# A change to a kernel

A Trainium2 kernel in Tile. Each change is traced through the code before it is run; then its result is given, and at the end why.

## The inputs

From the reference program:

~~~python
D_MODEL = 1024
BATCH = 1
SEQ = 2048
DEPTH = 2
N_A_LAYERS = DEPTH // 2
N_B_LAYERS = DEPTH - N_A_LAYERS
SSM_EXPAND = 2
D_INNER = SSM_EXPAND * D_MODEL
SSM_HEAD_DIM = 64
SSM_HEADS = D_INNER // SSM_HEAD_DIM
SSM_GROUPS = 4
SSM_STATE = 128
CONV_WIDTH = 4
CHUNK = 256
CONV_DIM = D_INNER + 2 * SSM_GROUPS * SSM_STATE
SSM_IN_DIM = D_INNER + CONV_DIM + SSM_HEADS
MLA_HEADS = 16
QK_NOPE = 64
QK_ROPE = 32
V_HEAD = 64
Q_LORA = 384
KV_LORA = 256
ROPE_BASE = 10000.0
Q_BLOCK = 128
MLA_IN_DIM = Q_LORA + MLA_HEADS * V_HEAD
EPS = 1e-6
kernel_name = "yoco_mamba2_mla_hybrid"
~~~

The reference program's inputs, by name, type and shape:

~~~text
x: float32 [1, 2048, 1024]
positions: int32 [1, 2048]
g_pre: float32 [2, 1024]
ssm_w_in: float32 [1, 1024, 5152]
ssm_conv_w: float32 [1, 4, 3072]
ssm_conv_b: float32 [1, 3072]
ssm_dt_bias: float32 [1, 32]
ssm_A_log: float32 [1, 32]
ssm_D: float32 [1, 32]
ssm_g_out: float32 [1, 2048]
ssm_w_out: float32 [1, 2048, 1024]
kv_g_in: float32 [1024]
kv_w_down: float32 [1024, 288]
kv_g_latent: float32 [256]
kv_w_up: float32 [256, 2048]
mla_w_in: float32 [1, 1024, 1408]
mla_g_q: float32 [1, 384]
mla_w_uq: float32 [1, 384, 1536]
mla_w_out: float32 [1, 1024, 1024]
g_final: float32 [1024]
~~~

## The kernel

This version passes the check below.

~~~python
from contextlib import ExitStack
import numpy as np
import concourse.bass as bass
import concourse.tile as tile
from concourse import mybir
from concourse._compat import with_exitstack
F32 = mybir.dt.float32
F32R = mybir.dt.float32r
BF16 = mybir.dt.bfloat16
I32 = mybir.dt.int32
AF = mybir.ActivationFunctionType
ALU = mybir.AluOpType
AX = mybir.AxisListType
PSUM = bass.MemoryType.PSUM
DRAM = bass.MemoryType.DRAM
P = 128
T = 2048
D = 1024
DI = 2048
G = 4
H = 32
NH = 16
EPS = 1e-6
TB = 512
NB = T // TB
KD = D // P
NEG = -1.0e30
WRAW = 3
WSP = 7
NHT = 7
NP = 44
LAG = 20
DEPTH = 2
CREDIT = {1: ("TV",), 2: ("", "TVTV"), 3: ("", "TV", "TVTV"), 4: ("", "TV", "", "TVTVTV")}
MAGIC = 12582912.0
TWO_PI = 6.283185307179586
PI_LO = 3.1415925
INV = [
    1.0, 0.5623413324356079, 0.3162277638912201, 0.17782793939113617,
    0.10000000149011612, 0.05623413249850273, 0.03162277489900589, 0.017782794311642647,
    0.009999999776482582, 0.005623413249850273, 0.003162277629598975, 0.0017782794311642647,
    0.0010000000474974513, 0.000562341301701963, 0.0003162277571391314, 0.00017782794020604342,
]
C1, C2, C3 = 6.28125, 1.93500518798828125e-3, 3.01991598196e-7
class Net:
    def __init__(self, tc, a):
        self.tc, self.nc, self.a = tc, tc.nc, a
        self.n = 0
        self.lag = 4
    def name(self, s):
        self.n += 1
        return f"{s}_{self.n}"
    def t(self, pool, tag, shape, dt=F32, bufs=None):
        return pool.tile(shape, dt, name=self.name(tag), tag=tag, bufs=bufs)
    def mm3(self, out, l_hi, l_lo, r_hi, r_lo, start, stop):
        mm = self.nc.tensor.matmul
        mm(out, l_hi, r_hi, start=start, stop=False)
        mm(out, l_hi, r_lo, start=False, stop=False)
        mm(out, l_lo, r_hi, start=False, stop=stop)
    def split(self, hi, lo, src, scale=None):
        nc = self.nc
        if scale is None:
            nc.scalar.activation(hi, src, AF.Copy)
            nc.vector.tensor_tensor(lo, src, hi.bitcast(F32), ALU.subtract)
        else:
            nc.scalar.activation(hi, src, AF.Copy, scale=scale)
            nc.vector.scalar_tensor_tensor(lo, src, scale, hi.bitcast(F32), ALU.mult, ALU.subtract)
    def wunit(self, src, n, scale=None):
        raw = self.t(self.wp, "wraw", [P, TB], bufs=WRAW)
        self.nc.sync.dma_start(raw[:, :n], src)
        w = self.t(self.wp, "wsp", [P, 2, TB], F32R, bufs=WSP)
        self.split(w[:, 0, :n], w[:, 1, :n], raw[:, :n], scale)
        return w
    def rsqrt(self, pool, ms, n):
        v = self.nc.vector
        x = self.t(pool, "rsx", [P, 4])[:, :n]
        v.tensor_scalar(x, ms, EPS, None, ALU.add)
        b = self.t(pool, "rsb", [P, 4], I32)[:, :n]
        v.tensor_scalar(b, x.bitcast(I32), 1, None, ALU.logical_shift_right)
        y = self.t(pool, "rsy", [P, 4], bufs=6)[:, :n]
        v.tensor_scalar(y.bitcast(I32), b, -1, 0x5F3759DF, ALU.mult, ALU.add)
        for _ in range(3):
            s = self.t(pool, "rss", [P, 4])[:, :n]
            v.tensor_tensor(s, y, y, ALU.mult)
            q = self.t(pool, "rsq", [P, 4])[:, :n]
            v.scalar_tensor_tensor(q, x, -0.5, s, ALU.mult, ALU.mult)
            y2 = self.t(pool, "rsy", [P, 4], bufs=6)[:, :n]
            v.scalar_tensor_tensor(y2, q, 1.5, y, ALU.add, ALU.mult)
            y = y2
        return y
    def rows_rms(self, tiles, junk, width):
        nc = self.nc
        ms = self.t(self.sm, "ms", [P, 4])
        for i, (x, j) in enumerate(zip(tiles, junk)):
            nc.scalar.activation(j, x, AF.Square, scale=float(width) ** -0.5,
                                 accum_out=ms[:, i:i + 1])
        return self.rsqrt(self.sm, ms[:, :len(tiles)], len(tiles))
    def transposed(self, tiles, k, tag="tr"):
        ps = self.t(self.pp, tag, [P, TB])
        for i, x in enumerate(tiles):
            self.nc.tensor.transpose(ps[:, i * P:(i + 1) * P], x[:, k * P:(k + 1) * P], self.ident)
        return ps
    def constants(self, cp):
        nc, a = self.nc, self.a
        self.ident = cp.tile([P, P], F32, name="ident")
        self.triu = cp.tile([P, P], F32, name="triu")
        nc.sync.dma_start(self.ident, a["c_ident"])
        nc.sync.dma_start(self.triu, a["c_triu"])
    def mamba(self, ctx):
        tc, nc, a = self.tc, self.nc, self.a
        cp = ctx.enter_context(tc.tile_pool(name="fc", bufs=1))
        self.wp = ctx.enter_context(tc.tile_pool(name="wp", bufs=4))
        self.sp = ctx.enter_context(tc.tile_pool(name="sp", bufs=2))
        self.sm = ctx.enter_context(tc.tile_pool(name="sm", bufs=4))
        self.pp = ctx.enter_context(tc.tile_pool(name="pp", bufs=2, space=PSUM))
        self.fd = ctx.enter_context(tc.tile_pool(name="fd", bufs=2, space=DRAM))
        def const(name, shape, src):
            t = cp.tile(shape, F32, name=name)
            nc.sync.dma_start(t, src)
            return t
        self.ones = cp.tile([P, P], F32, name="ones")
        nc.vector.memset(self.ones, 1.0)
        self.g0 = const("g0", [P, KD], a["g_pre0"])
        self.go = const("go", [P, 16], a["ssm_g_out"])
        cw = const("cw", [P, 24 * 4], a["conv_w"])
        cb = const("cb", [P, 24], a["conv_b"])
        self.cw = cp.tile([P, 24 * 4], F32, name="cwh")
        self.cb = cp.tile([P, 24], F32, name="cbh")
        nc.vector.tensor_scalar(self.cw, cw, 0.5, None, ALU.mult)
        nc.vector.tensor_scalar(self.cb, cb, 0.5, None, ALU.mult)
        self.dtb = const("dtb", [P, H], a["ssm_dt_bias"].partition_broadcast(P))
        self.ea = const("ea", [P, H], a["ssm_A_log"].partition_broadcast(P))
        nc.scalar.activation(self.ea, self.ea, AF.Exp)
        self.Dsk = const("Dsk", [P, H], a["ssm_D"].partition_broadcast(P))
        self.halo = cp.tile([P, 24, 3], F32, name="halo")
        nc.vector.memset(self.halo, 0.0)
        wdt = self.t(self.wp, "wraw", [P, TB], bufs=WRAW)
        nc.sync.dma_start(wdt[:, :KD * H].rearrange("p (k c) -> p k c", k=KD),
                          a["ssm_w_in"][:, DI + 3072:].rearrange("(k p) c -> p k c", p=P))
        self.wdt = cp.tile([P, 2, KD * H], F32R, name="wdt")
        self.split(self.wdt[:, 0, :], self.wdt[:, 1, :], wdt[:, :KD * H])
        self.state = [None] * G
        self.xT, self.dtv, self.conv, self.sz, self.yT, self.rr, self.hs = {}, {}, {}, {}, {}, {}, {}
        items = [(b, g) for b in range(NB) for g in range(G)]
        for part in (self.prep(0), self.steps(0), self.xbc(0, 0), self.zgate(0, 0)):
            for _ in part:
                pass
        for n, (b, g) in enumerate(items):
            parts, total = [], 0
            if n:
                parts.append(self.outp(*items[n - 1]))
                total += 8
            if n + 1 < len(items):
                if g == G - 1:
                    parts += [self.prep(b + 1), self.steps(b + 1)]
                    total += 5
                parts += [self.xbc(*items[n + 1]), self.zgate(*items[n + 1])]
                total += 24
            scan, done, step = self.ssd(b, g), 0, 0
            for part in parts:
                for _ in part:
                    step += 1
                    while done * total < 12 * step and done < 12:
                        next(scan, None)
                        done += 1
            for _ in scan:
                pass
        for _ in self.outp(*items[-1]):
            pass
    def prep(self, b):
        nc = self.nc
        xT = [self.t(self.sp, "xT", [P, 2, TB], F32R, bufs=9) for _ in range(KD)]
        for half in range(2):
            t0 = b * TB + half * 256
            xs = [self.t(self.sp, "h", [P, D], bufs=NHT) for _ in range(2)]
            for i in range(2):
                nc.sync.dma_start(xs[i], self.a["x"][t0 + i * P:t0 + (i + 1) * P, :])
            r = self.rows_rms(xs, [self.t(self.sp, "big", [P, D], bufs=2) for _ in xs], D)
            for i in range(2):
                nc.vector.tensor_scalar(xs[i], xs[i], r[:, i:i + 1], None, ALU.mult)
            cols = slice(half * 256, half * 256 + 256)
            for k in range(KD):
                ps = self.transposed(xs, k)
                self.split(xT[k][:, 0, cols], xT[k][:, 1, cols], ps[:, :256], self.g0[:, k:k + 1])
                if k % 4 == 3:
                    yield
        self.xT[b] = xT
    def xbc(self, b, g):
        nc, w_in, xT = self.nc, self.a["ssm_w_in"], self.xT[b]
        outs = []
        for chans, tag, bufs in (([16 + g, 20 + g], "BC", 4), ([4 * g + j for j in range(4)], "xs", 8)):
            banks = [self.t(self.pp, "mm", [P, TB], bufs=4) for _ in chans]
            for k in range(KD):
                rows = slice(k * P, (k + 1) * P)
                if tag == "BC":
                    raw = self.t(self.wp, "wraw", [P, TB], bufs=WRAW)
                    both = w_in[rows, DI + DI:DI + DI + 1024].rearrange("p (n q c) -> p n q c", n=2, q=G)
                    nc.sync.dma_start(raw[:, :256].rearrange("p (n c) -> p n c", n=2),
                                      both[:, :, g, :])
                    w = self.t(self.wp, "wsp", [P, 2, TB], F32R, bufs=WSP)
                    self.split(w[:, 0, :256], w[:, 1, :256], raw[:, :256])
                else:
                    w = self.wunit(w_in[rows, DI + g * 512:DI + (g + 1) * 512], 512)
                for i in range(len(chans)):
                    s = slice(i * P, (i + 1) * P)
                    self.mm3(banks[i], w[:, 0, s], w[:, 1, s], xT[k][:, 0, :], xT[k][:, 1, :],
                             k == 0, k == KD - 1)
                yield
            for i, ch in enumerate(chans):
                raw = self.t(self.sp, "craw", [P, TB + 3], bufs=2)
                nc.gpsimd.tensor_copy(raw[:, 0:3], self.halo[:, ch, :])
                nc.scalar.activation(raw[:, 3:], banks[i], AF.Copy)
                nc.gpsimd.tensor_copy(self.halo[:, ch, :], raw[:, TB:TB + 3])
                acc = self.t(self.sp, "cacc", [P, TB], bufs=2)
                wk = [self.cw[:, 4 * ch + k:4 * ch + k + 1] for k in range(4)]
                nc.scalar.activation(acc, raw[:, 0:TB], AF.Identity, scale=wk[0], bias=self.cb[:, ch:ch + 1])
                for k in range(1, 4):
                    nc.vector.scalar_tensor_tensor(acc, raw[:, k:k + TB], wk[k], acc, ALU.mult, ALU.add)
                o = self.t(self.sp, tag, [P, TB], bufs=bufs)
                nc.scalar.activation(o, acc, AF.Tanh)
                nc.vector.scalar_tensor_tensor(o, o, 1.0, acc, ALU.add, ALU.mult)
                outs.append(o)
        self.conv[b, g] = outs
    def zgate(self, b, g):
        nc, xT = self.nc, self.xT[b]
        banks = [self.t(self.pp, "mm", [P, TB], bufs=4) for _ in range(4)]
        for k in range(KD):
            w = self.wunit(self.a["ssm_w_in"][k * P:(k + 1) * P, g * 512:(g + 1) * 512], 512)
            for i in range(4):
                s = slice(i * P, (i + 1) * P)
                self.mm3(banks[i], xT[k][:, 0, s], xT[k][:, 1, s], w[:, 0, :], w[:, 1, :],
                         k == 0, k == KD - 1)
            yield
        out = []
        for i in range(4):
            sz = self.t(self.sp, "sz", [P, TB], bufs=5)
            nc.scalar.activation(sz, banks[i], AF.Tanh, scale=0.5)
            nc.vector.scalar_tensor_tensor(sz, sz, 1.0, banks[i], ALU.add, ALU.mult)
            out.append(sz)
        self.sz[b, g] = out
    def outp(self, b, g):
        nc, a, t0 = self.nc, self.a, b * TB
        if g == 0:
            self.hs[b] = [self.t(self.sp, "h", [P, D], bufs=NHT) for _ in range(4)]
            for i in range(4):
                nc.sync.dma_start(self.hs[b][i], a["x"][t0 + i * P:t0 + (i + 1) * P, :])
        hs, yT, rr = self.hs[b], self.yT.pop((b, g)), self.rr.pop((b, g))
        for n in range(2):
            banks = [self.t(self.pp, "mm", [P, TB], bufs=4) for _ in range(4)]
            for j in range(4):
                r0 = g * 512 + j * P
                w = self.wunit(a["ssm_w_out"][r0:r0 + P, n * 512:(n + 1) * 512], 512,
                               self.go[:, 4 * g + j:4 * g + j + 1])
                for i in range(4):
                    self.mm3(banks[i], yT[i][:, 0, j, :], yT[i][:, 1, j, :], w[:, 0, :], w[:, 1, :],
                             j == 0, j == 3)
                if j < 3:
                    yield
            for i in range(4):
                hv = hs[i][:, n * 512:(n + 1) * 512]
                nc.vector.scalar_tensor_tensor(hv, banks[i], rr[:, i:i + 1], hv, ALU.mult, ALU.add)
            yield
        if g == G - 1:
            for i in range(4):
                nc.sync.dma_start(self.h_d[t0 + i * P:t0 + (i + 1) * P, :], hs[i])
                if "dbg_h" in a:
                    nc.sync.dma_start(a["dbg_h"][t0 + i * P:t0 + (i + 1) * P, :], hs[i])
    def steps(self, b):
        nc, v, xT = self.nc, self.nc.vector, self.xT[b]
        ps = self.t(self.pp, "tr", [P, TB])
        for k in range(KD):
            h = slice(k * H, (k + 1) * H)
            self.mm3(ps[0:H, :], self.wdt[:, 0, h], self.wdt[:, 1, h], xT[k][:, 0, :], xT[k][:, 1, :],
                     k == 0, k == KD - 1)
        wk = [self.t(self.sp, "big", [P, D], bufs=2) for _ in range(2)]
        rt = wk[1][0:H, 512:1024]
        nc.scalar.activation(rt, ps[0:H, :], AF.Copy)
        ps = self.t(self.pp, "tr", [P, TB])
        for c in range(4):
            nc.tensor.transpose(ps[:, c * H:(c + 1) * H], rt[:, c * P:(c + 1) * P], self.ident[0:H, 0:H])
        raw, e, q, p, dA, cT = (wk[0][:, n * P:n * P + P] for n in range(6))
        def tmp(tag):
            return self.t(self.sp, tag, [P, P])
        def b4(x):
            return x.unsqueeze(1).to_broadcast([P, 4, H])
        def v4(x):
            return x.rearrange("p (c h) -> p c h", c=4)
        v.tensor_tensor(v4(raw), v4(ps[:, :P]), b4(self.dtb), ALU.add)
        v.scalar_tensor_tensor(e, raw, -1.0, raw, ALU.mult, ALU.max)
        nc.scalar.activation(e, e, AF.Exp, scale=-1.0)
        v.tensor_scalar(q, e, 2.0, None, ALU.add)
        v.reciprocal(q, q)
        v.tensor_tensor(e, e, q, ALU.mult)
        v.tensor_tensor(q, e, e, ALU.mult)
        v.tensor_scalar(p, q, 2.0 / 17, 2.0 / 15, ALU.mult, ALU.add)
        for n in (13, 11, 9, 7, 5, 3, 1):
            v.tensor_tensor(p, p, q, ALU.mult)
            v.tensor_scalar(p, p, 2.0 / n, None, ALU.add)
        v.tensor_tensor(p, p, e, ALU.mult)
        dt = tmp("d_dt")
        v.scalar_tensor_tensor(dt, raw, 0.0, p, ALU.max, ALU.add)
        v.tensor_tensor(v4(dA), v4(dt), b4(self.ea), ALU.mult)
        ps = self.t(self.pp, "tr", [P, TB])
        nc.tensor.matmul(ps[:, 0:P], self.triu, dA, start=True, stop=True)
        nc.tensor.matmul(ps[:, P:2 * P], self.ones, dA, start=True, stop=True)
        nc.tensor.matmul(ps[:, 2 * P:3 * P], dA, self.triu, start=True, stop=True)
        cum, ecum, dec, wend = tmp("d_cum"), tmp("d_ecum"), tmp("d_dec"), tmp("d_wend")
        nc.scalar.activation(cum, ps[:, 0:P], AF.Copy)
        nc.scalar.activation(ecum, cum, AF.Exp, scale=-1.0)
        nc.scalar.activation(dec, ps[:, P:2 * P], AF.Exp, scale=-1.0)
        v.tensor_tensor(wend, ps[:, P:2 * P], cum, ALU.subtract)
        nc.scalar.activation(wend, wend, AF.Exp, scale=-1.0)
        v.tensor_tensor(wend, wend, dt, ALU.mult)
        v.tensor_copy(cT, ps[:, 2 * P:3 * P])
        d = self.fd.tile([P, P], F32, name=self.name("cumT"), tag="cumT")
        nc.sync.dma_start(d, cT)
        self.dtv[b] = dt, cum, ecum, dec, wend, d
        yield
    def ssd(self, b, g):
        nc, v, act = self.nc, self.nc.vector, self.nc.scalar.activation
        dt, cum, ecum, dec, wend, cumT = self.dtv[b]
        BT, CT, *xs = self.conv.pop((b, g))
        szs = self.sz.pop((b, g))
        ms = self.t(self.sm, "ms", [P, 4])
        self.yT[b, g] = []
        def v8(x):
            return x.rearrange("p (h d) -> p h d", h=8)
        for c in range(4):
            s = slice(c * P, (c + 1) * P)
            h0 = c * H + g * 8
            def heads(x):
                return x[:, h0:h0 + 8].unsqueeze(2).to_broadcast([P, 8, 64])
            first = b == 0 and c == 0
            last = b == NB - 1 and c == 3
            E = self.t(self.sp, "big", [P, D], bufs=2).rearrange("p (h t) -> p h t", h=8)
            nc.sync.dma_start(E.rearrange("p h t -> p (h t)"),
                              cumT[h0:h0 + 8, :].rearrange("h t -> (h t)").partition_broadcast(P))
            pb = self.t(self.pp, "tr", [P, TB])
            nc.tensor.transpose(pb[:, 0:P], BT[:, s], self.ident)
            nc.tensor.matmul(pb[:, P:2 * P], BT[:, s], CT[:, s], start=True, stop=True)
            Bt = self.t(self.sp, "Bt", [P, P], bufs=2)
            act(Bt, pb[:, 0:P], AF.Copy)
            CB = self.t(self.sp, "CB", [P, P], bufs=2)
            v.tensor_tensor(CB, pb[:, P:2 * P], self.triu, ALU.mult)
            for h in range(8):
                v.tensor_scalar(E[:, h, :], E[:, h, :], cum[:, h0 + h:h0 + h + 1], 0.0, ALU.subtract, ALU.max)
            act(E, E, AF.Exp, scale=-1.0)
            v.tensor_tensor(E, E, CB.unsqueeze(1).to_broadcast([P, 8, P]), ALU.mult)
            yield
            px = self.t(self.pp, "tr", [P, TB])
            for j in range(4):
                nc.tensor.transpose(px[:, j * P:(j + 1) * P], xs[j][:, s], self.ident)
            Xd = self.t(self.sp, "Xd", [P, TB], bufs=2)
            v.tensor_tensor(v8(Xd), v8(px), heads(dt), ALU.mult)
            Xw = self.t(self.sp, "Xw", [P, TB], bufs=2)
            y = self.t(self.sp, "y", [P, TB], bufs=3)
            for h in range(8):
                hc = slice(h * 64, (h + 1) * 64)
                act(Xw[:, hc], px[:, hc], AF.Copy, scale=wend[:, h0 + h:h0 + h + 1])
                act(y[:, hc], px[:, hc], AF.Copy, scale=self.Dsk[:, g * 8 + h:g * 8 + h + 1])
            yi = self.t(self.pp, "yy", [P, TB])
            for h in range(8):
                hc = slice(h * 64, (h + 1) * 64)
                nc.tensor.matmul(yi[:, hc], E[:, h, :], Xd[:, hc], start=True, stop=True)
            v.tensor_tensor(y, y, yi, ALU.add)
            if not first:
                pi = self.t(self.pp, "yy", [P, TB])
                nc.tensor.matmul(pi, CT[:, s], self.state[g], start=True, stop=True)
                t = self.t(self.sp, "yt", [P, TB], bufs=2)
                v.tensor_tensor(v8(t), v8(pi), heads(ecum), ALU.mult)
                v.tensor_tensor(y, y, t, ALU.add)
            if not last:
                pst = self.t(self.pp, "yy", [P, TB])
                nc.tensor.matmul(pst, Bt, Xw, start=True, stop=True)
                if first:
                    st = self.state[g] = self.t(self.sp, f"st{g}", [P, TB], bufs=1)
                    v.tensor_copy(st, pst)
                else:
                    st = self.state[g]
                    v.tensor_tensor(v8(st), v8(st), heads(dec), ALU.mult)
                    v.tensor_tensor(st, st, pst, ALU.add)
            yield
            v.tensor_tensor(y, y, szs[c], ALU.mult)
            junk = self.t(self.sp, "yt", [P, TB], bufs=2)
            act(junk, y, AF.Square, scale=0.5 * 512.0 ** -0.5, accum_out=ms[:, c:c + 1])
            ps = self.t(self.pp, "tr", [P, TB])
            for j in range(4):
                nc.tensor.transpose(ps[:, j * P:(j + 1) * P], y[:, j * P:(j + 1) * P], self.ident)
            u = self.t(self.sp, "yT", [P, 2, 4, P], F32R, bufs=5)
            self.split(u[:, 0], u[:, 1], ps.rearrange("p (j t) -> p j t", j=4))
            self.yT[b, g].append(u)
            yield
        r = self.rsqrt(self.sm, ms, 4)
        rr = self.t(self.sm, "rr", [P, 4])
        v.tensor_scalar(rr, r, 0.5, None, ALU.mult)
        self.rr[b, g] = rr
    def mla(self, ctx):
        tc, nc, a = self.tc, self.nc, self.a
        cp = ctx.enter_context(tc.tile_pool(name="mc", bufs=1))
        self.wp = ctx.enter_context(tc.tile_pool(name="mw", bufs=4))
        self.sp = ctx.enter_context(tc.tile_pool(name="msp", bufs=2))
        self.sm = ctx.enter_context(tc.tile_pool(name="msm", bufs=4))
        self.pp = ctx.enter_context(tc.tile_pool(name="mpp", bufs=2, space=PSUM))
        def const(name, shape, src):
            t = cp.tile(shape, F32, name=name)
            nc.sync.dma_start(t, src)
            return t
        self.g1 = const("g1", [P, KD], a["g_pre1"])
        self.gk = const("gk", [P, KD], a["kv_g_in"])
        self.gkl = const("gkl", [P, 2], a["kv_g_latent"])
        self.gqs = const("gq", [P, 3], a["mla_g_q"])
        nc.vector.tensor_scalar(self.gqs, self.gqs, 96.0 ** -0.5, None, ALU.mult)
        self.inv = const("invf", [P, 1], a["c_inv"])
        self.halfpi = cp.tile([P, 1], F32, name="halfpi")
        nc.vector.memset(self.halfpi, TWO_PI / 4)
        for b in range(NB):
            self.mla_in(b)
    def normed(self, b):
        nc = self.nc
        hs = []
        for i in range(4):
            h = self.t(self.sp, "h", [P, D], bufs=6)
            r0 = b * TB + i * P
            nc.sync.dma_start(h, self.h_d[r0:r0 + P, :])
            hs.append(h)
        r = self.rows_rms(hs, [self.t(self.sp, "junk", [P, D], bufs=2) for _ in hs], D)
        for i in range(4):
            nc.vector.tensor_scalar(hs[i], hs[i], r[:, i:i + 1], None, ALU.mult)
        out = []
        for k in range(KD):
            ps = self.transposed(hs, k)
            u = self.t(self.sp, "hT", [P, 2, TB], F32R, bufs=13)
            self.split(u[:, 0, :], u[:, 1, :], ps)
            out.append((u[:, 0, :], u[:, 1, :]))
        return out
    def rope_tables(self, b):
        nc, v = self.nc, self.nc.vector
        pi = self.t(self.sp, "rk", [P, TB], I32, bufs=2)
        nc.sync.dma_start(pi, self.a["positions"][b * TB:(b + 1) * TB].partition_broadcast(P))
        ang = self.t(self.sp, "cs", [P, TB], bufs=3)
        v.tensor_copy(ang, pi)
        v.tensor_scalar(ang, ang, self.inv[:, 0:1], None, ALU.mult)
        k = self.t(self.sp, "rk", [P, TB], bufs=2)
        v.tensor_scalar(k, ang, 1.0 / TWO_PI, MAGIC, ALU.mult, ALU.add)
        v.tensor_scalar(k, k, MAGIC, None, ALU.subtract)
        for c in (C1, C2, C3):
            v.scalar_tensor_tensor(ang, k, -c, ang, ALU.mult, ALU.add)
        v.tensor_scalar(ang, ang, PI_LO, -PI_LO, ALU.min, ALU.max)
        cos = self.t(self.sp, "cs", [P, TB], bufs=3)
        v.scalar_tensor_tensor(cos, ang, -1.0, ang, ALU.mult, ALU.max)
        nc.scalar.activation(cos, cos, AF.Sin, scale=-1.0, bias=self.halfpi)
        nc.scalar.activation(ang, ang, AF.Sin)
        return cos, ang
    def rope(self, p1, p2, cos, sin, d1, d2, n, t0):
        nc, v = self.nc, self.nc.vector
        for pa, fa, pb, fb, op, d in ((p1, cos, p2, sin, ALU.subtract, d1), (p1, sin, p2, cos, ALU.add, d2)):
            x = self.t(self.sp, "rx", [P, TB], bufs=3)
            y = self.t(self.sp, "ry", [P, TB], bufs=2)
            v.tensor_tensor(x[:n], pa[:n], fa[:n], ALU.mult)
            v.tensor_tensor(y[:n], pb[:n], fb[:n], ALU.mult)
            v.tensor_tensor(x[:n], x[:n], y[:n], op)
            u = self.t(self.sp, "ev", [P, 2, TB], F32R, bufs=5)
            self.split(u[:n, 0, :], u[:n, 1, :], x[:n])
            nc.sync.dma_start(d[:, :, t0:t0 + TB], u[:n].bitcast(F32))
    def token_gemm(self, hT, w, n, width):
        banks = [self.t(self.pp, "mm", [P, TB], bufs=4) for _ in range(4)]
        for k in range(n):
            u = w(k)
            for i in range(4):
                s = slice(i * P, (i + 1) * P)
                self.mm3(banks[i][:, :width], hT[k][0][:, s], hT[k][1][:, s],
                         u[:, 0, :width], u[:, 1, :width], k == 0, k == n - 1)
        return banks
    def chan_gemm(self, xT, w, n):
        banks = [self.t(self.pp, "mm", [P, TB], bufs=4) for _ in range(4)]
        for k in range(n):
            u = w(k)
            for i in range(4):
                s = slice(i * P, (i + 1) * P)
                self.mm3(banks[i], u[:, 0, s], u[:, 1, s], xT[k][0], xT[k][1],
                         k == 0, k == n - 1)
        return banks
    def latent(self, banks, width, total, gain, tags):
        nc = self.nc
        raw = [self.t(self.sp, "lraw", [P, D], bufs=4) for _ in range(4)]
        for i in range(4):
            nc.scalar.activation(raw[i][:, :total], banks[i][:, :total], AF.Copy)
        r = self.rows_rms([x[:, :width] for x in raw], [x[:, 512:512 + width] for x in raw], width)
        nrm = [x[:, 512:512 + width] for x in raw]
        for i in range(4):
            nc.vector.tensor_scalar(nrm[i], raw[i][:, :width], r[:, i:i + 1], None, ALU.mult)
        out = []
        for k in range(width // P):
            ps = self.transposed(nrm, k)
            u = [self.t(self.sp, t, [P, TB], F32R, bufs=n) for t, n in tags]
            self.split(u[0], u[1], ps, gain[:, k:k + 1])
            out.append(u)
        return out, raw
    def mla_in(self, b):
        nc, a, v = self.nc, self.a, self.nc.vector
        t0 = b * TB
        hT = self.normed(b)
        cos, sin = self.rope_tables(b)
        banks = self.token_gemm(
            hT, lambda k: self.wunit(a["kv_w_down"][k * P:(k + 1) * P, :], 288, self.gk[:, k:k + 1]), KD, 288)
        cT, raw = self.latent(banks, 256, 288, self.gkl, (("clat", 4), ("clat", 4)))
        pk = []
        for j in range(2):
            ps = self.t(self.pp, "tr", [P, TB])
            for i in range(4):
                nc.tensor.transpose(ps[0:16, i * P:(i + 1) * P], raw[i][:, 256 + 16 * j:272 + 16 * j], self.ident)
            pk.append(ps)
        self.rope(pk[0], pk[1], cos, sin, self.kr_d[0:16], self.kr_d[16:32], 16, t0)
        w_in = a["mla_w_in"]
        banks = self.token_gemm(
            hT, lambda k: self.wunit(w_in[k * P:(k + 1) * P, 0:384], 384, self.g1[:, k:k + 1]), KD, 384)
        qT, _ = self.latent(banks, 384, 384, self.gqs, (("qlat", 6), ("qlat", 6)))
        for n in range(2):
            c0 = 384 + n * 512
            banks = self.chan_gemm(
                hT, lambda k: self.wunit(w_in[k * P:(k + 1) * P, c0:c0 + 512], 512, self.g1[:, k:k + 1]), KD)
            for i in range(4):
                sz = self.t(self.sp, "sz", [P, TB], bufs=5)
                nc.scalar.activation(sz, banks[i], AF.Tanh, scale=0.5)
                v.scalar_tensor_tensor(sz, sz, 1.0, banks[i], ALU.add, ALU.mult)
                r0 = n * 512 + i * P
                nc.sync.dma_start(self.gate_d[r0:r0 + P, t0:t0 + TB], sz)
        for n in range(2):
            banks = self.chan_gemm(
                cT, lambda k: self.wunit(a["kv_w_up"][k * P:(k + 1) * P, n * 512:(n + 1) * 512], 512), 2)
            for i in range(4):
                u = self.t(self.sp, "ev", [P, 2, TB], F32R, bufs=5)
                self.split(u[:, 0, :], u[:, 1, :], banks[i])
                r0 = n * 512 + i * P
                nc.sync.dma_start(self.kn_d[r0:r0 + P, :, t0:t0 + TB], u.bitcast(F32))
        for n in range(2):
            banks = self.token_gemm(
                cT, lambda k: self.wunit(a["kv_w_up"][k * P:(k + 1) * P, 1024 + n * 512:1536 + n * 512], 512), 2, 512)
            for i in range(4):
                u = self.t(self.sp, "ev", [P, 2, TB], F32R, bufs=5)
                uv = u.rearrange("p a b -> p (a b)").rearrange("p (h s d) -> p h s d", h=8, s=2)
                self.split(uv[:, :, 0, :], uv[:, :, 1, :], banks[i].rearrange("p (h d) -> p h d", h=8))
                nc.sync.dma_start(self.v_d[t0 + i * P:t0 + (i + 1) * P, n * 1024:(n + 1) * 1024],
                                  u.rearrange("p a b -> p (a b)").bitcast(F32))
        for n in range(3):
            banks = self.chan_gemm(
                qT, lambda k: self.wunit(a["mla_w_uq"][k * P:(k + 1) * P, n * 512:(n + 1) * 512], 512), 3)
            if n < 2:
                for i in range(4):
                    u = self.t(self.sp, "ev", [P, 2, TB], F32R, bufs=5)
                    self.split(u[:, 0, :], u[:, 1, :], banks[i])
                    r0 = n * 512 + i * P
                    nc.sync.dma_start(self.qn_d[r0:r0 + P, :, t0:t0 + TB], u.bitcast(F32))
            else:
                for i in range(2):
                    self.rope(banks[i], banks[2 + i], cos, sin, self.q1_d[i * P:(i + 1) * P],
                              self.q2_d[i * P:(i + 1) * P], P, t0)
    def attention(self, ctx):
        tc, nc, a, v = self.tc, self.nc, self.a, self.nc.vector
        cp = ctx.enter_context(tc.tile_pool(name="ac", bufs=1))
        hp = ctx.enter_context(tc.tile_pool(name="hp", bufs=2))
        sp = ctx.enter_context(tc.tile_pool(name="asp", bufs=2))
        pp = ctx.enter_context(tc.tile_pool(name="app", bufs=1, space=PSUM))
        idb = cp.tile([P, P], BF16, name="idb")
        v.tensor_copy(idb, self.ident)
        mk = cp.tile([P, 256], BF16, name="mk")
        mf = cp.tile([P, P], F32, name="mf")
        nc.sync.dma_start(mf, a["c_mask"])
        v.tensor_copy(mk[:, 0:P], mf)
        v.memset(mk[:, P:], NEG)
        def load(h, n):
            ts = slice(n * TB, (n + 1) * TB)
            Q = self.t(hp, "Q", [96, 2, TB], F32R, bufs=4)
            K = self.t(hp, "K", [96, 2, TB], F32R, bufs=8)
            V = self.t(hp, "V", [P, 4, P], F32R, bufs=8)
            nc.gpsimd.dma_start(K[0:64], self.kn_d[h * 64:(h + 1) * 64, :, ts])
            nc.gpsimd.dma_start(K[64:96], self.kr_d[:, :, ts])
            nc.gpsimd.dma_start(Q[0:64], self.qn_d[h * 64:(h + 1) * 64, :, ts])
            nc.gpsimd.dma_start(Q[64:80], self.q1_d[h * 16:(h + 1) * 16, :, ts])
            nc.gpsimd.dma_start(Q[80:96], self.q2_d[h * 16:(h + 1) * 16, :, ts])
            nc.gpsimd.dma_start(V, self.v_d[ts, h * P:(h + 1) * P].rearrange("(k p) d -> p k d", p=P))
            return Q, K, V
        def scores(h, qb, st):
            tiles[h, qb] = load(h, qb)
            Q = tiles[h, qb][0]
            late = []
            for j in range(4):
                qs = slice(j * P, (j + 1) * P)
                kv = qb * TB + (256 if j < 2 else 512)
                nb = -(-kv // TB)
                mx = self.t(sp, "mx", [P, 4], bufs=4)
                banks = []
                for n in range(nb):
                    if late:
                        late.pop(0)()
                    w = min(TB, kv - n * TB)
                    s = self.t(pp, "S", [P, TB], bufs=4)
                    K = tiles[h, n][1]
                    self.mm3(s[:, :w], Q[:, 0, qs], Q[:, 1, qs], K[:, 0, :w], K[:, 1, :w], True, n < nb - 1)
                    if n == nb - 1:
                        if j % 2 == 0:
                            nc.tensor.matmul(s[:, w - 256:w], idb, mk, start=False, stop=True)
                        else:
                            nc.tensor.matmul(s[:, w - P:w], idb, mk[:, 0:P], start=False, stop=True)
                    if True:
                        v.tensor_reduce(mx[:, n:n + 1], s[:, :w], AX.X, ALU.max)
                    banks.append((s, w))
                    yield CREDIT[nb][n]
                nm = self.t(sp, "nm", [P, 1], bufs=4)
                if True:
                    v.tensor_reduce(nm, mx[:, :nb], AX.X, ALU.max, negate=True)
                p = []
                sm = self.t(sp, "sm", [P, 4], bufs=4)
                st["P"].append(p)
                def exp(n, j=j, nb=nb, banks=banks, nm=nm, p=p, sm=sm):
                    s, w = banks[n]
                    if True:
                        x = self.t(sp, "Pr", [P, TB], bufs=NP)
                        nc.scalar.activation(x[:, :w], s[:, :w], AF.Exp, bias=nm, accum_out=sm[:, n:n + 1])
                        p.append(x)
                    if n == nb - 1:
                        v.tensor_reduce(sums[h][:, 4 * qb + j:4 * qb + j + 1], sm[:, :nb], AX.X, ALU.add)
                late += [lambda n=n, f=exp: f(n) for n in range(nb)]
            for f in late:
                f()
        def turn(h, qb, kb, st):
            jj = kb - 4 * qb
            j0 = 0 if jj <= 0 else min(jj, 2)
            pt = self.t(pp, "PT", [P, TB], bufs=3)
            for j in range(j0, 4):
                nc.tensor.transpose(pt[:, j * P:(j + 1) * P],
                                    st["P"][j][kb // 4][:, kb % 4 * P:kb % 4 * P + P], self.ident)
            u = self.t(sp, "PTs", [P, 2, TB], F32R, bufs=5)
            c = slice(j0 * P, TB)
            self.split(u[:, 0, c], u[:, 1, c], pt[:, c])
            return u, c
        def values(h, qb, kb, st, u, c):
            V = tiles[h, kb // 4][2]
            if kb == 0:
                st["O"] = self.t(pp, "O", [P, TB], bufs=1)
            nk = 4 * qb + 4
            nc.tensor.matmul(st["O"][:, c], V[:, kb % 4, :], u[:, 0, c], start=kb == 0, stop=False)
            nc.tensor.matmul(st["O"][:, c], V[:, kb % 4, :], u[:, 1, c], start=False, stop=kb == nk - 1)
            if kb == nk - 1:
                finish(h, qb, st)
        def finish(h, qb, st):
            o = self.t(sp, "Os", [P, TB], bufs=3)
            nc.scalar.activation(o, st["O"], AF.Copy)
            for half in range(2):
                nc.sync.dma_start(self.o_d[half, h * 64:(h + 1) * 64, qb * TB:(qb + 1) * TB],
                                  o[half * 64:(half + 1) * 64, :])
            if qb == NB - 1:
                ri = self.t(sp, "ri", [P, 16], bufs=2)
                v.reciprocal(ri, sums[h])
                v.tensor_scalar(ri, ri, 0.5, None, ALU.mult)
                ps = self.t(pp, "PT", [P, TB], bufs=3)
                nc.tensor.transpose(ps[:16, 0:P], ri, self.ident)
                r = self.t(sp, "rT", [16, P], bufs=2)
                nc.scalar.activation(r, ps[:16, 0:P], AF.Copy)
                nc.sync.dma_start(self.ri_d[h].rearrange("(j q) -> j q", q=P), r)
        jobs = [(h, qb) for h in range(NH) for qb in range(NB)]
        tiles = {}
        states = [{"P": []} for _ in jobs]
        sums = {}
        def ahead():
            for n, (h, qb) in enumerate(jobs):
                if qb == 0:
                    sums[h] = self.t(sp, "sum", [P, 16], bufs=3)
                yield from scores(h, qb, states[n])
        units = [(h, qb, kb, states[n]) for n, (h, qb) in enumerate(jobs) for kb in range(4 * qb + 4)]
        held = []
        def work(what):
            if what == "T" and units:
                a = units.pop(0)
                held.append((a, turn(*a)))
            elif what == "V" and held and (len(held) > DEPTH or not units):
                a, (u, c) = held.pop(0)
                values(*a, u, c)
        step = 0
        for credit in ahead():
            step += 1
            if step > LAG:
                for what in credit:
                    work(what)
        while units or held:
            work("T")
            work("V")
    def back(self, ctx):
        tc, nc, a, v = self.tc, self.nc, self.a, self.nc.vector
        cp = ctx.enter_context(tc.tile_pool(name="bc", bufs=1))
        self.wp = ctx.enter_context(tc.tile_pool(name="bw", bufs=2))
        self.sp = ctx.enter_context(tc.tile_pool(name="bsp", bufs=2))
        self.sm = ctx.enter_context(tc.tile_pool(name="bsm", bufs=4))
        self.pp = ctx.enter_context(tc.tile_pool(name="bpp", bufs=2, space=PSUM))
        gf = cp.tile([P, D], F32, name="gf")
        nc.sync.dma_start(gf, a["g_final"].partition_broadcast(P))
        w = []
        for k in range(KD):
            row = []
            for n in range(2):
                raw = self.t(self.wp, "wraw", [P, TB])
                nc.sync.dma_start(raw, a["mla_w_out"][k * P:(k + 1) * P, n * 512:(n + 1) * 512])
                u = cp.tile([P, 2, TB], F32R, name=f"wo{k}_{n}")
                self.split(u[:, 0, :], u[:, 1, :], raw)
                row.append(u)
            w.append(row)
        for b in range(NB):
            hs = []
            for i in range(4):
                r0 = b * TB + i * P
                h = self.t(self.sp, "h", [P, D], bufs=6)
                nc.sync.dma_start(h, self.h_d[r0:r0 + P, :])
                hs.append(h)
            oT = []
            ts = slice(b * TB, (b + 1) * TB)
            for k in range(KD):
                rows = slice(k * P, (k + 1) * P)
                o = self.t(self.sp, "o", [P, TB], bufs=3)
                o2 = self.t(self.sp, "o2", [P, TB], bufs=3)
                gt = self.t(self.sp, "gt", [P, TB], bufs=3)
                rb = self.t(self.sp, "rb", [P, TB], bufs=3)
                nc.sync.dma_start(o, self.o_d[0, rows, ts])
                nc.sync.dma_start(o2, self.o_d[1, rows, ts])
                nc.sync.dma_start(gt, self.gate_d[rows, ts])
                for j in range(2):
                    nc.sync.dma_start(rb[j * 64:(j + 1) * 64], self.ri_d[2 * k + j, ts].partition_broadcast(64))
                v.tensor_tensor(o, o, o2, ALU.add)
                v.tensor_tensor(gt, gt, rb, ALU.mult)
                v.tensor_tensor(o, o, gt, ALU.mult)
                u = self.t(self.sp, "oT", [P, 2, TB], F32R, bufs=10)
                self.split(u[:, 0, :], u[:, 1, :], o)
                oT.append(u)
            for n in range(2):
                banks = [self.t(self.pp, "mm", [P, TB], bufs=6) for _ in range(4)]
                for k in range(KD):
                    for i in range(4):
                        s = slice(i * P, (i + 1) * P)
                        self.mm3(banks[i], oT[k][:, 0, s], oT[k][:, 1, s], w[k][n][:, 0, :], w[k][n][:, 1, :],
                                 k == 0, k == KD - 1)
                for i in range(4):
                    hv = hs[i][:, n * 512:(n + 1) * 512]
                    v.tensor_tensor(hv, hv, banks[i], ALU.add)
            junk = [self.t(self.sp, "junk", [P, D]) for _ in range(4)]
            r = self.rows_rms(hs, junk, D)
            for i in range(4):
                r0 = b * TB + i * P
                v.scalar_tensor_tensor(hs[i], hs[i], r[:, i:i + 1], gf, ALU.mult, ALU.mult)
                nc.sync.dma_start(a["out"][r0:r0 + P, :], hs[i])
    def run(self):
        tc = self.tc
        with ExitStack() as whole:
            cp = whole.enter_context(tc.tile_pool(name="const", bufs=1))
            dp = whole.enter_context(tc.tile_pool(name="dram", bufs=1, space=DRAM))
            self.constants(cp)
            self.h_d = dp.tile([T, D], F32, name="h_d")
            self.gate_d = dp.tile([D, T], F32, name="gate_d")
            self.o_d = dp.tile([2, D, T], F32, name="o_d")
            self.ri_d = dp.tile([NH, T], F32, name="ri_d")
            self.qn_d = dp.tile([1024, 2, T], F32, name="qn_d")
            self.q1_d = dp.tile([256, 2, T], F32, name="q1_d")
            self.q2_d = dp.tile([256, 2, T], F32, name="q2_d")
            self.kn_d = dp.tile([1024, 2, T], F32, name="kn_d")
            self.kr_d = dp.tile([32, 2, T], F32, name="kr_d")
            self.v_d = dp.tile([T, 2048], F32, name="v_d")
            for part in (self.mamba, self.mla, self.attention, self.back):
                with ExitStack() as ctx:
                    if part == self.attention:
                        ctx.enter_context(tc.manual_schedule(engines={mybir.EngineType.PE}))
                    part(ctx)
def layout(x, positions, g_pre, ssm_w_in, ssm_conv_w, ssm_conv_b, ssm_dt_bias, ssm_A_log, ssm_D,
           ssm_g_out, ssm_w_out, kv_g_in, kv_w_down, kv_g_latent, kv_w_up, mla_w_in, mla_g_q,
           mla_w_uq, mla_w_out, g_final):
    def cols(v):
        return np.asarray(v).reshape(-1, P).T
    i = np.arange(P)
    up = np.asarray(kv_w_up).reshape(256, NH, 2, 64)
    uq = np.asarray(mla_w_uq)[0].reshape(384, NH, 96)
    out = {
        "x": np.asarray(x)[0], "positions": np.asarray(positions)[0],
        "g_pre0": cols(g_pre[0]), "g_pre1": cols(g_pre[1]), "ssm_w_in": np.asarray(ssm_w_in)[0],
        "conv_w": np.asarray(ssm_conv_w)[0].reshape(4, 24, P).transpose(2, 1, 0).reshape(P, 96),
        "conv_b": cols(ssm_conv_b[0]), "ssm_dt_bias": np.asarray(ssm_dt_bias)[0],
        "ssm_A_log": np.asarray(ssm_A_log)[0], "ssm_D": np.asarray(ssm_D)[0],
        "ssm_g_out": cols(ssm_g_out[0]), "ssm_w_out": np.asarray(ssm_w_out)[0],
        "kv_g_in": cols(kv_g_in), "kv_w_down": np.asarray(kv_w_down), "kv_g_latent": cols(kv_g_latent),
        "kv_w_up": np.concatenate([up[:, :, 0].reshape(256, 1024), up[:, :, 1].reshape(256, 1024)], axis=1),
        "mla_w_in": np.asarray(mla_w_in)[0], "mla_g_q": cols(mla_g_q[0]),
        "mla_w_uq": np.concatenate([uq[:, :, 0:64].reshape(384, 1024), uq[:, :, 64:80].reshape(384, 256),
                                    uq[:, :, 80:96].reshape(384, 256)], axis=1),
        "mla_w_out": np.asarray(mla_w_out)[0], "g_final": np.asarray(g_final),
        "c_ident": np.eye(P, dtype=np.float32),
        "c_triu": (i[:, None] <= i[None, :]).astype(np.float32),
        "c_mask": np.where(i[:, None] >= i[None, :], 0.0, NEG).astype(np.float32),
        "c_inv": np.tile(np.array(INV, np.float32), P // 16)[:, None],
    }
    return {k: np.ascontiguousarray(v) for k, v in out.items()}
def kernel(**inputs):
    import concourse.bacc as bacc
    from concourse.bass_utils import run_bass_kernel_spmd
    arrays = layout(**inputs)
    nc = bacc.Bacc("TRN2", target_bir_lowering=False, num_devices=1)
    aps = {}
    for k, v in arrays.items():
        aps[k] = nc.dram_tensor(f"in_{k}_dram", v.shape, mybir.dt.from_np(v.dtype), kind="ExternalInput").ap()
    aps["out"] = nc.dram_tensor("out_0_dram", (T, D), F32, kind="ExternalOutput").ap()
    with tile.TileContext(nc, schedule_with_timeline_sim=True) as tc:
        Net(tc, aps).run()
    r = run_bass_kernel_spmd(nc, [{f"in_{k}_dram": v for k, v in arrays.items()}], core_ids=[0])
    return r.results[0]["out_0_dram"].reshape(1, T, D)
~~~

## The check

Each version is built for the chip and then run in the instruction-level simulator with its race detector on. The run must end, and the outputs must be finite and agree with the reference within bounds. A version can fail by a data race, a semaphore race, a deadlock, NaN or inf, wrong values, a read of memory that it has not written, or a refusal by the build. The simulator fills memory that was never written with NaN and refuses most reads of bytes that still belong to an earlier tile. Tile gives a tile its slot at its first write; tiles of one tag take their slots in the order in which the code first writes them, while other ready work may be reordered; a deadlock over slots is found when the kernel is built. The race detector takes semaphore waits and drains, with what follows from them, as order. Queue order serves between TensorE's matmuls and transposes, except in the row-tile case below; on another engine it does not order a compute instruction's write after an earlier compute instruction's read, whatever the distance. It also counts as data races, when nothing orders them, two engines on one PSUM bank and 32-partition quadrant, reads included; two matmuls from different row tiles of one tiling mode into one bank and quadrant; and two Pool instructions in which different Q7 cores both read or both write the same 16 partitions, the cores being counted from each operand's start partition. A wait on an engine's compute instruction covers its earlier compute instructions. Most reads of SBUF or PSUM bytes last written under another tensor's name are refused, padding included.

## Change 1, to the kernel above

~~~diff
--- before.py
+++ after.py
@@ -26,8 +26,9 @@
 KD = D // P
 NEG = -1.0e30
 WRAW = 3
+MANUAL = lambda n: (n.attention, n.mamba)
 WSP = 7
-NHT = 7
+NHT = 8
 NP = 44
 LAG = 20
 DEPTH = 2
@@ -140,8 +141,9 @@
         self.wdt = cp.tile([P, 2, KD * H], F32R, name="wdt")
         self.split(self.wdt[:, 0, :], self.wdt[:, 1, :], wdt[:, :KD * H])
         self.state = [None] * G
-        self.xT, self.dtv, self.conv, self.sz, self.yT, self.rr, self.hs = {}, {}, {}, {}, {}, {}, {}
+        self.xn, self.xT, self.dtv, self.conv, self.sz, self.yT, self.rr, self.hs = {}, {}, {}, {}, {}, {}, {}, {}
         items = [(b, g) for b in range(NB) for g in range(G)]
+        self.load_x(0)
         for part in (self.prep(0), self.steps(0), self.xbc(0, 0), self.zgate(0, 0)):
             for _ in part:
                 pass
@@ -151,11 +153,12 @@
                 parts.append(self.outp(*items[n - 1]))
                 total += 8
             if n + 1 < len(items):
-                if g == G - 1:
-                    parts += [self.prep(b + 1), self.steps(b + 1)]
-                    total += 5
                 parts += [self.xbc(*items[n + 1]), self.zgate(*items[n + 1])]
                 total += 24
+            if g == G - 2 and b + 1 < NB:
+                self.load_x(b + 1)
+                parts += [self.prep(b + 1), self.steps(b + 1)]
+                total += 3
             scan, done, step = self.ssd(b, g), 0, 0
             for part in parts:
                 for _ in part:
@@ -167,24 +170,25 @@
                 pass
         for _ in self.outp(*items[-1]):
             pass
+    def load_x(self, b):
+        nc = self.nc
+        self.xn[b] = xs = [self.t(self.sp, "h", [P, D], bufs=NHT) for _ in range(4)]
+        for i in range(4):
+            r0 = b * TB + i * P
+            nc.sync.dma_start(xs[i], self.a["x"][r0:r0 + P, :])
+        r = self.rows_rms(xs, [self.t(self.sp, "yt", [P, D], BF16, bufs=2) for _ in xs], D)
+        for i in range(4):
+            nc.vector.tensor_scalar(xs[i], xs[i], r[:, i:i + 1], None, ALU.mult)
     def prep(self, b):
-        nc = self.nc
-        xT = [self.t(self.sp, "xT", [P, 2, TB], F32R, bufs=9) for _ in range(KD)]
-        for half in range(2):
-            t0 = b * TB + half * 256
-            xs = [self.t(self.sp, "h", [P, D], bufs=NHT) for _ in range(2)]
-            for i in range(2):
-                nc.sync.dma_start(xs[i], self.a["x"][t0 + i * P:t0 + (i + 1) * P, :])
-            r = self.rows_rms(xs, [self.t(self.sp, "big", [P, D], bufs=2) for _ in xs], D)
-            for i in range(2):
-                nc.vector.tensor_scalar(xs[i], xs[i], r[:, i:i + 1], None, ALU.mult)
-            cols = slice(half * 256, half * 256 + 256)
-            for k in range(KD):
-                ps = self.transposed(xs, k)
-                self.split(xT[k][:, 0, cols], xT[k][:, 1, cols], ps[:, :256], self.g0[:, k:k + 1])
-                if k % 4 == 3:
-                    yield
-        self.xT[b] = xT
+        xs = self.xn.pop(b)
+        self.xT[b] = []
+        for k in range(KD):
+            ps = self.transposed(xs, k)
+            u = self.t(self.sp, "xT", [P, 2, TB], F32R, bufs=8)
+            self.split(u[:, 0, :], u[:, 1, :], ps, self.g0[:, k:k + 1])
+            self.xT[b].append(u)
+            if k % 4 == 3:
+                yield
     def xbc(self, b, g):
         nc, w_in, xT = self.nc, self.a["ssm_w_in"], self.xT[b]
         outs = []
@@ -764,7 +768,7 @@
             self.v_d = dp.tile([T, 2048], F32, name="v_d")
             for part in (self.mamba, self.mla, self.attention, self.back):
                 with ExitStack() as ctx:
-                    if part == self.attention:
+                    if part in MANUAL(self):
                         ctx.enter_context(tc.manual_schedule(engines={mybir.EngineType.PE}))
                     part(ctx)
 def layout(x, positions, g_pre, ssm_w_in, ssm_conv_w, ssm_conv_b, ssm_dt_bias, ssm_A_log, ssm_D,
~~~

### Trace

1. Hunks in order.
- `MANUAL` is a new lambda returning `(n.attention, n.mamba)`. `NHT` goes from 7 to 8, the slots of tag `h` (4096 bytes each).
- `self.xn` is added, and `self.load_x(0)` runs before `prep(0)`.
- In the item loop, `prep(b + 1)` and `steps(b + 1)` move from g = 3 to g = 2, behind `xbc` and `zgate`, with total += 3. `load_x(b + 1)` runs before the parts.
- `load_x` takes four `h` tiles and bf16 junk under tag `yt`. `prep` transposes four row tiles per k, and `xT` goes from 9 slots to 8.
- `run` enters `manual_schedule(engines={PE})` for mamba too, so TensorE keeps code order there. Tags `tr` (2 banks), `mm` (4) and `yy` (2) fall under it.

2. Space. `h` gains one slot of 1024 × 4 = 4096 bytes. `xT` loses one slot of 2 × 512 × 4 = 4096 bytes. The `yt` junk is 1024 × 2 = 2048 bytes, equal to the 512 × 4 bytes of the existing `yt`. The sum does not move. PSUM stays 2 + 4 + 2 = 8 banks.

3. Operands of `load_x`. Is a bf16 output next to `accum_out=ms[:, i:i + 1]` a trouble? `ms` is fp32, and the Trainium skill's activation-table page states that the accumulator adds fp32 results, with bf16 or fp32 operands working alike. The junk is never read. Each of the four junk tiles is released after its single write, so two slots serve. `xs` is written by DMA, scaled by `r`, then read by `prep` under the same names. `self.load_x(0)` precedes `prep(0)`, and `load_x(b + 1)` precedes its `prep`. Closed.

4. Tag `h`. First writes run xn0, hs0, xn1, hs1 and so on, four tiles each. At item (b,2), hs[b] is live until `outp(b,3)` in item (b+1,0), and xn[b+1] is added: 8 of 8. xn[b+1] ends inside item (b,2). hs[b+1] starts in item (b+1,1), after hs[b] ended. Closed.

5. Tag `xT` with 8 slots. The new tile k waits for the last reader of xT[b][k], in `zgate(b,3)`. At g = 2 the parts are outp(b,1), xbc(b,3), zgate(b,3), prep(b+1), steps(b+1), so the readers precede the writer in TensorE order. `cols` is gone, and each tile is written whole, 512 columns. Closed.

6. Tag `big`, 2 slots: `steps` takes both, and `E` of a running `ssd` holds one from segment 1 to segment 2 of a chunk. Is `E` live when `steps(b+1)` runs? The total there is 8 + 24 + 3 = 35. After `prep`'s second yield, step = 34, and 12 × 34 = 408. 11 × 35 = 385 is below 408, so done becomes 12. All segments have been issued, so no `E` is live. Closed. The `d_*` tags have 2 slots, used for b and b+1 only.

7. Tag `sz`, 5 slots. At g = 2 `zgate` evacuates after step 32: 12 × 32 = 384, 10 × 35 = 350 < 384, 11 × 35 = 385 is not, so done = 11. One old tile (chunk 3) and four new ones make 5. Elsewhere the total is 32 or 24 and done = 12 there. Closed.

8. Now the TensorE order forced on all of mamba. A fixed queue is safe where, in code order, the live tiles of each tag stay within its slots. Where they exceed them, the earlier version could move matmuls ahead; now it cannot. Tag `yT` has 5 slots: `u = self.t(self.sp, "yT", [P, 2, 4, P], F32R, bufs=5)`. The previous item's four are read by `outp` up to its eighth step (n = 1, j = 3). A second new tile, from segment 6, therefore needs those matmuls done first.
- Total 35: after step 7, 84/35 gives done = 3; after step 8, 96/35 gives 3. One new tile: 4 + 1 = 5.
- Total 32: after step 7, done = 3; after step 8, done = 3. Again 5.
- First item: there is no previous `yT`.

9. Last item, n = 15, (3,3). `n + 1 < len(items)` is false and g = 3, so the only part is `outp(3,2)` and total = 8. By `while done * total < 12 * step`, done after each step is:
- step 1: 2; step 2: 3; step 3: 5; step 4: 6;
- step 5: 8; step 6: 9; step 7: 11; step 8: 12.
Segment 3, after step 2, writes the fifth `yT`. Segment 6, after step 4, needs a sixth while `outp` still has steps 5 to 8 to issue.

10. Does TensorE get through to step 8? Follow `tr`, two slots A and B.
- Segment 6 runs `nc.tensor.transpose(ps[...], y[...], self.ident)` into A. Then `self.split(u[:, 0], u[:, 1], ps...)` makes the first write of the sixth `yT`. No slot is free: each old yT[i] is read at `banks[i]`, n = 1, j = 3, that is step 8. The split waits, and A stays held because the split reads it.
- Step 5: the matmuls of n = 1, j = 0 go through. The `mm` banks of n = 0 were evacuated in step 4's code.
- Segment 7 puts `pb` in B, evacuated by `act(Bt, ...)` and the `CB` product. Segment 8 puts `px` in B, evacuated by `Xd`, `Xw` and `y`. Other engines may pass over the waiting split, so B comes free both times.
- Step 6: matmuls of j = 1.
- Segment 9 (chunk 2, third part) transposes into B. Its split needs a seventh `yT`, first written after the sixth, so it waits too. A and B are both held.
- Step 7: matmuls of j = 2.
- Segment 10 (chunk 3, first part) issues `nc.tensor.transpose(pb[:, 0:P], BT[:, s], self.ident)`. `pb` is a `tr` tile with no free slot.
- Step 8's matmuls stand behind this transpose in TensorE's order.

11. Is there a way out of that ring? The transpose waits for A or B; A waits for the split; the split waits for an old `yT`; the old `yT` waits for step 8; step 8 waits for the transpose. The order of ScalarE and VectorE does not enter. `outp` reads all four old tiles in step 8, so none is released early: `for i in range(4): self.mm3(banks[i], yT[i][:, 0, j, :], ...)` runs for every j. Without the fixed order, step 8's matmuls have their inputs and banks ready and can run ahead of the transpose, which fits the earlier version passing with the same last item.

12. Remaining places. `part in MANUAL(self)` compares bound methods by equality, so mamba does match and the fixed order is in force. `outp(3,3)` after the loop is never reached. The moved reads in steps 3 to 7 show no race, since Tile orders tracked accesses.

13. Weighing. Space, operands and the `h`, `xT`, `big` and `sz` counts close. The one fault is the circular wait over `yT` and `tr` in the last item, met on every schedule that keeps TensorE in code order. Such a slot cycle is found when the kernel is built. The forecast is a deadlock. The remaining doubt is whether the manual schedule holds code order as strictly as taken here.

Verdict before the run: it deadlocks (chance of passing: 7 in 100).

### Result

The version deadlocked.

~~~text
DeadlockException: Deadlock detected!
Tile yT_2971_15332 (needed by I-15333, InstActivation from kernel.py::64) is waiting for a slot of tag 'yT' of pool 'sp' (bufs=5); all of that tag's slots are held by yT_2787_14371, yT_2820_14551, yT_2861_14777, yT_2907_15035, yT_2952_15220.
Tile tr_2998_15466 (needed by I-15467, InstMatmult from kernel.py::343) is waiting for a slot of tag 'tr' of pool 'pp' (bufs=2); all of that tag's slots are held by tr_2970_15327, tr_2993_15439.
Tile wsp_3047_15697 (needed by I-15698, InstActivation from kernel.py::67) is waiting for a slot of tag 'wsp' of pool 'wp' (bufs=7); all of that tag's slots are held by wsp_3009_15525, wsp_3031_15587, wsp_3033_15604, wsp_3035_15621, wsp_3037_15638, wsp_3043_15663, wsp_3045_15680.
If the tiles on a line above must be live at the same time, raise bufs= for their tag or give some of them another tag.
  line 810, in kernel: with tile.TileContext(nc, schedule_with_timeline_sim=True) as tc:
~~~

## Trying a fix

Steps 9 to 11 found this: yT_2971 is the second yT of item (3,3), the sixth with the four old ones, blocked behind yT_2787 to yT_2952, and tr_2998 is `pb`, blocked by tr_2970 and tr_2993. The wsp line only follows. The repair must issue step 8 before segment 6; pacing does so without space.

~~~diff
--- before.py
+++ after.py
@@ -155,5 +155,5 @@
             if n + 1 < len(items):
                 parts += [self.xbc(*items[n + 1]), self.zgate(*items[n + 1])]
-                total += 24
+            total += 24
             if g == G - 2 and b + 1 < NB:
                 self.load_x(b + 1)
~~~

The last item now has total 32. After step 8, 12 × 8 = 96 = 3 × 32, so done stays 3: one new yT beside four old, 5 of 5. Segments 4 to 12 follow in the drain loop, behind step 8's matmuls. Totals 24, 32 and 35 elsewhere and all space are unchanged. The main risk is a second fault that the deadlock hid, in `load_x`, `prep` or the fixed order. Chance of passing: 88 in 100.

The patched version passed the check.

The pass confirms that this pacing removes the ring and that no second fault shows; the patched version was not run on a chip. It cures the fault and keeps all of change 1. It gives up interleaving in the last item: segments 4 to 12 follow step 8 of `outp(3,2)`. "must issue step 8 before segment 6" is too strong: before segment 10 would do. No other place needs mending.

## Why change 1 failed

Under a fixed TensorE order, a tile may wait for a slot whose release lies in matmuls behind it in code only while TensorE can still reach those matmuls. Here the waiting splits held both `tr` slots, and a transpose ahead of those matmuls needed a third. The rule comes from the code and the message. The passing kernel paces its last item alike, but TensorE was not fixed in mamba there, so the releasing matmuls could likely run ahead.

On a chip. The build stops while the instructions are being ordered, so no program exists and nothing reaches a chip.

The trace in hindsight. Steps 9 to 11 decided it; their counts hold on recomputation, including 6, 9 and 11 segments after steps 4, 6 and 7.

Step 12 is false where it says "`outp(3,3)` after the loop is never reached". The waiting `wsp_3047` is its n = 1, j = 2 weight, and `wsp_3031` to `wsp_3045` are its earlier weights, so its weight splits were reached; its matmuls were not.

Step 6 dates `done` = 12 one step late: it is reached after step 33, as 385 is below 12 × 33 = 396. Its conclusion stands.

Step 11 added a guess, which its ring does not need, that the unfixed order lets step 8 run ahead, and step 13 doubted how strictly the schedule holds code order. The message settles that doubt for this build: the step 8 weight `wsp_3009` stayed held behind the transpose. The patched version passed with the fixed order still in force for mamba, which bears out the counts of the other items in steps 7 and 8.

To carry over. When TensorE is fixed to code order over interleaved generators, recount the live tiles of each tag in the last item too, where a smaller `total` issues the scan faster than the reads that free its slots.
